# A change to a kernel

A Trainium2 kernel in raw Bass. Each change is traced through the code before it is run; then its result is given, and at the end why.

## The inputs

From the reference program:

~~~python
D_MODEL = 1024
BATCH = 1
SEQ = 256
DEPTH = 1
NSA_WIDTH = D_MODEL // 2
POOL_WIDTH = D_MODEL // 4
SGU_WIDTH = D_MODEL // 4
MIX_WIDTH = NSA_WIDTH + POOL_WIDTH + SGU_WIDTH
NSA_HEADS = 8
NSA_KV_GROUPS = 2
HEADS_PER_GROUP = NSA_HEADS // NSA_KV_GROUPS
HEAD_DIM = NSA_WIDTH // NSA_HEADS
KV_WIDTH = NSA_KV_GROUPS * HEAD_DIM
GATE_WIDTH = NSA_HEADS * 3
CMP_STRIDE = 16
CMP_LEN = 2 * CMP_STRIDE
CMP_HIDDEN = 2 * HEAD_DIM
SEL_BLOCK = 64
SEL_TOPK = 16
N_LOCAL_SEL = 2
SEL_RATIO = SEL_BLOCK // CMP_STRIDE
SEL_AGG = (1.0, 2.0, 2.0, 2.0, 1.0)
FORCE_SCORE = 1e9
WINDOW = 512
Q_BLOCK = 128
REL_BUCKETS = 32
REL_MAX_DIST = 1024
POOL_WINDOWS = (2, 4, 8, 16)
POOL_GROUPS = len(POOL_WINDOWS)
POOL_CH = POOL_WIDTH // POOL_GROUPS
SGU_GROUPS = 4
SGU_CH = SGU_WIDTH // SGU_GROUPS
SGU_CHUNK = 128
IN_WIDTHS = (NSA_WIDTH, KV_WIDTH, KV_WIDTH, KV_WIDTH, KV_WIDTH, KV_WIDTH, KV_WIDTH,
             GATE_WIDTH, POOL_WIDTH, SGU_WIDTH, SGU_WIDTH)
MEM_LEN = 256
def setup_inputs(seed=0):
    out = dict(first_inputs(seed))
    for name, value in second_inputs(seed + 1).items():
        if name != "x":
            out[name + "_2"] = value
    return out
def setup_inputs(seed=0):
    import zlib
    import numpy as np
    out = dict(_drawn_inputs(seed))
    spreads = {}
    factors = {'cmp_b1': 8.0,
     'cmp_b2': 8.0,
     'sgu_norm_b': 8.0,
     'conv_b': 6.794,
     'norm_mix_2': 5.807,
     'gdn_norm_2': 8.0,
     'dsa_q_norm_2': 8.0,
     'dsa_k_norm_2': 8.0,
     'conv_dw_b_2': 8.0,
     'conv_ln_g_2': 64.0,
     'conv_ln_b_2': 43.938,
     'norm_mem_2': 8.0,
     'norm_cross_2': 8.0,
     'xa_q_norm_2': 8.0,
     'xa_k_norm_2': 8.0,
     'norm_mlp_2': 15.185}
    for name, (base, spread) in spreads.items():
        noise = np.random.default_rng([zlib.crc32(name.encode()), seed]).standard_normal(out[name].shape)
        drawn = base * np.exp(spread * noise) if base else spread * noise
        out[name] = __import__('jax').numpy.asarray(drawn.astype(out[name].dtype))
    for name, factor in factors.items():
        out[name] = (out[name] * factor).astype(out[name].dtype)
    return out
~~~

## The kernel

This version passes the check below. Parts that the changes do not touch are left out, as marked.

~~~python
from contextlib import ExitStack
import numpy as np
import concourse.bass as bass
from concourse import mybir
F32 = mybir.dt.float32
F32R = mybir.dt.float32r
ALU = mybir.AluOpType
ACT = mybir.ActivationFunctionType
AX = mybir.AxisListType.X
P = 128
SEQ = 256
TT = SEQ // P
D = 1024
KD = D // P
# ... lines 15 to 23 left out
CMP_LEN = 32
# ... lines 25 to 27 left out
FFN = ((11 * D // 4) // 128) * 128
# ... lines 29 to 41 left out
MLP_UNITS = 4 * D // 256
# ... lines 43 to 57 left out
PAR, NPAR = columns([
    ("gains", 8 * KD), ("cmp_pos", 2 * CMP_PAIRS), ("cmp_b1", 2), ("cmp_w2", 128), ("cmp_b2k", 1),
# ... lines 60 to 65 left out
CON, NCON = columns([
    ("ident", 128), ("neg_half", 8), ("eps", 8), ("root_scale", 1), ("root_bias", 1), ("pick_col", 64),
# ... lines 68 to 72 left out
PAR_FIRST = PAR["gains"][1]
EPS_VALUES = [EPS, 64 * EPS, P * EPS, 0, 0, 0, 0, 0]
GAIN = {n: i for i, n in enumerate(["mix", "memkv", "mem", "ffn", "mix2", "mem2", "cross", "mlp"])}
def shape_constants():
# ... lines 77 to 84 left out
    put("ident", np.eye(P))
# ... lines 86 to 119 left out
WHOLE = ("q0", ("mk", 2), ("mk", 3), ("xq", 0), ("m1", 0))
SPLIT_INPUTS_2 = ("ug0", "ug1", "cq", "ck")
SPLIT_INPUTS = ("q0", "q1", "kcvc", "kskw", "vsvw", "pool", "u", "v")
SPLIT_PRODUCTS = ("mk", "mv", "out", "mq", "wo", "up", "down", "qkv", "z", "out2", "xq", "xwo", "m1", "m2")
SPLIT_STAGES = ("mix", "memkv", "mem", "ffn", "mix2", "cross", "mlp")
# ... lines 125 to 128 left out
MEM_DIM = D // MEM_HEADS
STATS = [(n, t) for n in ("mix", "memkv", "out_post", "mem", "mem2", "wo_post", "ffn", "down_post", "mix2", "cross", "mlp") for t in range(TT)] + [
    ("sgu", t) for t in range(TT)]
NSTAT = len(STATS)
def plan():
    tiles = []
    def norm(stage):
        tiles.extend(("normT", stage, t, half) for t in range(TT) for half in range(2))
# ... lines 137 to 144 left out
    tiles.extend(("mk", c) for c in range(2))
    tiles.extend(("cmp_pT", t) for t in range(TT))
    tiles.extend(("pT", t, h) for h in range(HEADS) for t in range(TT))
    tiles.append(("mk", 2))
    norm("mem")
    tiles.append(("mk", 3))
# ... lines 151 to 159 left out
    tiles.append(("xk", 0))
    norm("ffn")
    tiles.append(("xk", 1))
    tiles.extend(("up", j) for j in range(FFN_PAIRS))
    tiles.append(("cross_v", 0))
    norm("mix2")
    tiles.append(("cross_v", 1))
# ... lines 167 to 170 left out
    tiles.extend((("kk", 0), ("kk", 1), ("ln_var",), ("qk", 0), ("qk", 1)))
# ... lines 172 to 178 left out
    for n in range(NCHUNK):
# ... lines 180 to 186 left out
        elif n == 2:
            tiles.extend(("row_all", "xk", i) for i in range(2))
# ... lines 189 to 196 left out
    units += [("mk", 0), ("mk", 1)] + [("mv", c) for c in range(4)] + [("out", c) for c in MIX_ORDER]
    units += [("mq", 0), ("mk", 2), ("mk", 3)] + [("mq", c) for c in range(1, 4)] + [("wo", c) for c in range(4)]
    units += [("up", 0), ("xk", 0), ("xk", 1)]
# ... lines 200 to 204 left out
    units += ["ug0", ("xv", 0), ("xv", 1), "ug1", "cq", "ck", "ab"] + [("qkv", i) for i in range(6)] + [("z", 0), ("z", 1)]
# ... lines 206 to 218 left out
def block_kernel(nc, a, out):
    ctx = ExitStack()
    with ctx:
# ... lines 222 to 226 left out
        x = sb("x_res", [P, TT, D])
        xn = sb("x_normed", [P, TT, D])
        hT = sb("hT", [P, KD, SEQ])
        mixT = sb("mixT", [P, KD, SEQ])
        par = sb("par", [P, NPAR])
        con = sb("con", [P, NCON])
        post_gain = sb("post_gain", [P, D])
# ... lines 234 to 249 left out
        def cut(at, *shape):
            n = int(np.prod(shape))
            assert at + n <= ARENA
            v = arena[:, at:at + n]
            if len(shape) == 1:
                return v
            names = "abcd"[:len(shape)]
            return v.rearrange(f"p ({' '.join(names)}) -> p {' '.join(names)}", **dict(zip(names, shape)))
# ... lines 258 to 266 left out
        ident = conc("ident")
        gains = parc("gains").rearrange("p (s k) -> p s k", k=KD)
# ... lines 269 to 272 left out
        tile_full = sem("tile_full")
# ... lines 274 to 278 left out
        def bank(name):
            return banks[TILE[name] % NB]
        def full(name):
            return tile_full, TILE[name] + 1
        def drained(name):
            return tile_read[TILE[name] % NB], TILE[name] // NB + 1
        def reader(name):
            return tile_read[TILE[name] % NB]
# ... lines 287 to 292 left out
        def weights(name, *shape):
            v = ring[:, UNIT[name] % RING, :]
            n = int(np.prod(shape))
            names = "abcd"[:len(shape)]
            return v[:, 0:n].rearrange(f"p ({' '.join(names)}) -> p {' '.join(names)}", **dict(zip(names, shape)))
# ... lines 298 to 305 left out
        act_parts += [("mix", "out", c) for c in MIX_ORDER] + [("rows", "mem", t, half) for t in range(TT) for half in range(2)]
        act_parts += [("mix", "wo", c) for c in range(4)] + [("rows", "ffn", t, half) for t in range(TT) for half in range(2)]
        act_parts += [("rows", "mix2", t, half) for t in range(TT) for half in range(2)]
# ... lines 309 to 330 left out
        def loaded(name):
            return unit_loaded[UNIT[name] % RING], 16 * (UNIT[name] // RING + 1)
# ... lines 333 to 343 left out
        squares = sem("squares_summed")
        rstd_ready = sem("rstd_ready")
        normed = sem("x_normed_ready")
# ... lines 347 to 426 left out
        vm = cut(18432, TT, D)
        norm_target = {"mem": cut(24576, KD, SEQ), "mem2": mixT}
# ... lines 429 to 443 left out
        act_s = {"mix": (cut_split(12800, KD, SEQ), cut_split(24576, KD, SEQ)),
                 "memkv": (cut_split(24576, KD, SEQ), cut_split(3072, KD, SEQ)),
                 "mix2": (cut_split(24576, KD, SEQ), cut_split(7168, KD, SEQ))}
        act_s.update({stage: (at_rest[:, 0], at_rest[:, 1]) for stage in
                      ("out", "mem", "wo", "ffn", "out2", "cross", "xwo", "mlp")})
# ... lines 449 to 454 left out
        phases = ((SPLIT_INPUTS, (None, 20480, 8704)), (("mk", "mv"), (None, 20480)),
# ... lines 456 to 458 left out
        for kinds, slots in phases:
            phase_units = [u for u in split_units if (u if isinstance(u, str) else u[0]) in kinds]
            for i, u in enumerate(phase_units):
                at = slots[i % len(slots)]
                slot_of_unit[u] = extra_slot.rearrange("p (s n) -> p s n", s=2) if at is None else cut_split(at, 2, 2048)
# ... lines 464 to 502 left out
        exp_decay = hT[:, 0:GDN_HEADS, :]
        xv = post_gain[:, :].rearrange("p (s n) -> p s n", s=TT)
# ... lines 505 to 510 left out
        l2_sq = xn[:, :, :].rearrange("p t d -> p (t d)").rearrange("p (h t) -> p h t", h=8)
# ... lines 512 to 522 left out
        xk_sq = mixT[:, 0:4, :]
# ... lines 524 to 526 left out
        STATI = {n: i for i, n in enumerate(STATS)}
        def stat(name, j=0):
            c = 2 * STATI[name] + j
            return stats[:, c:c + 1]
        hT_free = {"mix": None, "memkv": full(("gates",)), "mem": acc_filled(("mv", 3)), "mem2": acc_filled(("out", 3)), "ffn": full(("mk", 3)),
                   "mix2": None, "cross": full(("abw",)), "mlp": full(("xq", 1))}
# ... lines 533 to 535 left out
        LAST_OF_UNIT.update({("xv", c): full(("cross_v", 1)) for c in range(2)})
# ... lines 537 to 562 left out
        def source(u):
# ... lines 564 to 575 left out
            wide = {"mk": "w_mk", "mq": "w_mq"}
# ... lines 577 to 579 left out
            if kind in tall:
                return (2, D), rows(a[tall[kind]], i)
# ... lines 582 to 587 left out
            if kind == "xk":
                return (KD, 256), cols(xa_wkv, 256 * i, 256)
            if kind == "xv":
# ... lines 591 to 595 left out
            return (2, D), rows(a[{"out2": "w_out2", "xwo": "xa_wo", "m2": "mlp_w2"}[kind]], i)
        block = ctx.enter_context(nc.Block())
        @block.sync
        def _(sp):
            def load(u):
# ... lines 601 to 604 left out
                shape, src = source(u)
                sp.dma_start(weights(u, *shape), src).then_inc(unit_loaded[i % RING], 16)
# ... lines 607 to 624 left out
        def _(pool):
# ... lines 626 to 630 left out
            def rstd(name, halves, n=D):
                pool.wait_ge(squares, STATI[name] + 1)
                if halves:
                    link(pool.tensor_tensor(stat(name), stat(name), stat(name, 1), ALU.add))
                link(pool.tensor_scalar(stat(name), stat(name), 1.0 / n, EPS, ALU.mult, ALU.add))
                pool.tensor_tensor(stat(name), stat(name), conc("neg_half")[:, 0:1], ALU.pow).then_inc(rstd_ready, 1)
            def load_post_gain(n):
# ... lines 638 to 640 left out
                pool.dma_start(post_gain[:, :], bass.AP(tensor=g.tensor, offset=g.offset, ap=[[0, P], [1, D]])).then_inc(gain_in, 16)
# ... lines 642 to 659 left out
            src, spare = pool_a, [pool_b, pool_c, pool_b, pool_c]
            for g, w in enumerate(POOL_WINDOWS):
                dst = spare[g]
# ... lines 663 to 669 left out
            for t in range(TT):
                pool.wait_ge(sgu_stat, t + 1)
                link(pool.tensor_scalar(stat(("sgu", t), 1), stat(("sgu", t), 1), EPS, None, ALU.add))
                link(pool.tensor_tensor(stat(("sgu", t), 1), stat(("sgu", t), 1), conc("neg_half")[:, 0:1], ALU.pow))
            for t in range(TT):
                link(pool.tensor_scalar(v_n[:, t, :], v_g[:, t, :], stat(("sgu", t)), stat(("sgu", t), 1),
# ... lines 676 to 679 left out
            for name in STATS:
# ... lines 681 to 684 left out
                if name in (("mem", 1), ("ffn", 1)):
                    load_post_gain(1 if name[0] == "mem" else 2)
# ... lines 687 to 691 left out
            def conv_taps(first, end):
                for w in range(first, end):
# ... lines 694 to 710 left out
            for t in range(TT):
                pool.tensor_copy(pair_of[t][:, :, 1, :], conc("block_eye").unsqueeze(1).broadcast_to([P, GDN_HEADS, CHUNK])
# ... lines 713 to 741 left out
        def _(act):
            chain = [0]
            def link(ins):
                chain[0] += 1
                ins.then_inc(act_chain, 1)
                act.wait_ge(act_chain, chain[0])
# ... lines 748 to 754 stand in the diff
                        link(ins)
                ins.then_inc(squares, 1)
            def drain(name, dst, src, func=ACT.Copy, **kw):
                act.wait_ge(*full(name))
                return act.activation(dst, src, func, **kw)
            split_done = [0]
            def high_parts(last):
                while split_done[0] < min(last + 1, len(split_units)):
                    i = split_done[0]
                    u = split_units[i]
                    act.wait_ge(*loaded(u))
                    if held_before[u] is not None:
                        act.wait_ge(*LAST_OF_UNIT[held_before[u]])
                    act.activation(slot_of(u)[:, 0, :], weights(u, 2048), ACT.Copy).then_inc(high_ready, 1)
                    split_done[0] += 1
            def high_rows(stage):
                for t in range(TT):
                    for half in range(2):
                        act.wait_ge(*drained(("normT", stage, t, half)))
                        act.activation(act_s[stage][0][:, 4 * half:4 * half + 4, P * t:P * t + P],
                                       norm_target.get(stage, hT)[:, 4 * half:4 * half + 4, P * t:P * t + P], ACT.Copy
# ... lines 776 to 789 left out
            act.wait_ge(*full(("normT", "mix", 1, 1)))
            act.dma_start(xn[:, :, :], a["mem"].rearrange("(t p) d -> p t d", p=P)).then_inc(mem_in, 16)
# ... lines 792 to 805 left out
            for t in range(TT):
                square(("memkv", t), [xn[:, t, :]])
# ... lines 808 to 819 left out
            high_parts(upto(("mk", 1)))
# ... lines 821 to 834 left out
            for c in range(2):
                high_parts(upto(("mv", 1)) + c)
                drain(("mk", c), kmT[:, 2 * c:2 * c + 2, :], halves(("mk", c))).then_inc(reader(("mk", c)), 1)
# ... lines 838 to 843 left out
            def high_mix(product, c, src, ready=None):
                if ready is not None:
# ... lines 846 to 850 left out
            for c in MIX_ORDER[:2]:
                high_mix("out", c, mixT[:, 2 * c:2 * c + 2, :])
# ... lines 853 to 864 left out
            post_squares("out", "out_post")
            next_squares("mem", 0)
            def drain_keys(c):
                drain(("mk", c), kmT[:, 2 * c:2 * c + 2, :], halves(("mk", c))).then_inc(reader(("mk", c)), 1)
            drain_keys(2)
            high_rows("mem")
            act.wait_ge(*full(("normT", "mem", 1, 1)))
            act.dma_start(xn[:, :, :], a["mem2"].rearrange("(t p) d -> p t d", p=P)).then_inc(mem2_in, 16)
# ... lines 873 to 876 left out
            for c in range(3):
# ... lines 878 to 880 left out
                if c == 0:
                    high_parts(upto(("mq", 3)))
                    act.wait_ge(mem2_in, 16)
                    for t in range(TT):
                        square(("mem2", t), [xn[:, t, :]])
                elif c == 1:
                    high_parts(upto(("wo", 0)))
                    for t in range(TT):
                        act.wait_ge(rstd_ready, STATI[("mem2", t)] + 1)
                        act.activation(xn[:, t, :], xn[:, t, :], ACT.Copy, scale=stat(("mem2", t))).then_inc(normed, 1)
# ... lines 891 to 905 left out
            next_squares("ffn", 2)
            def drain_cross_keys(c):
                drain(("xk", c), xkT[:, 2 * c:2 * c + 2, :], halves(("xk", c))).then_inc(reader(("xk", c)), 1)
            drain_cross_keys(0)
            high_rows("ffn")
# ... lines 911 to 936 left out
            next_squares("mix2", 4)
            def drain_cross_values(t):
                drain(("cross_v", t), xv[:, t, :], bank(("cross_v", t))[:, :]).then_inc(reader(("cross_v", t)), 1)
            drain_cross_values(0)
            high_rows("mix2")
# ... lines 942 to 971 left out
            for i in range(2):
                act.wait_ge(*drained(("xk", i)))
# ... lines 974 to 1072 left out
            for c in range(2):
                ins = act.activation(mixT[:, 6 + c, :], conv_y[:, c, :], ACT.Silu, scale=parc("ln_g")[:, c:c + 1],
                                     bias=parc("ln_b")[:, c:c + 1])
            ins.then_inc(conv_mix, 1)
            for n in range(NCHUNK):
# ... lines 1078 to 1080 left out
                if n == 0:
                    drain(("do",), mixT[:, 4:6, :], halves(("do",))).then_inc(reader(("do",)), 1)
                    act.wait_ge(*drained(("do",)))
                    act.wait_ge(conv_mix, 1)
                    for c in MIX_ORDER[:2]:
                        high_mix("out2", c, mixT[:, 2 * c:2 * c + 2, :])
# ... lines 1087 to 1093 left out
            for c in MIX_ORDER[2:]:
                high_mix("out2", c, mixT[:, 2 * c:2 * c + 2, :], drained(("row_all", "o", c)))
# ... lines 1096 to 1142 left out
        def _(dve):
# ... lines 1144 to 1148 left out
            def scale_rows(stage, src):
                for t in range(TT):
                    dve.wait_ge(rstd_ready, STATI[(stage, t)] + 1)
                    dve.tensor_scalar(xn[:, t, :], src(t), stat((stage, t)), None, ALU.mult).then_inc(normed, 1)
            def low_rows(stage, t, half):
                high, low = act_s[stage]
                at = slice(4 * half, 4 * half + 4), slice(P * t, P * t + P)
# ... lines 1156 to 1161 stand in the diff
                    dve.wait_ge(*free)
                pieces = [(t, half) for t in range(TT) for half in range(2)]
                for t, half in pieces:
                    name = ("normT", stage, t, half)
                    dve.wait_ge(*full(name))
                    g = gains[:, GAIN[stage], 4 * half:4 * half + 4].unsqueeze(2).broadcast_to([P, 4, P])
                    dve.tensor_tensor(to[:, 4 * half:4 * half + 4, P * t:P * t + P],
                                      bank(name)[:, :].rearrange("p (k t) -> p k t", k=4), g,
                                      ALU.mult).then_inc(reader(name), 1)
                if stage in SPLIT_STAGES and stage != "memkv":
                    for t, half in pieces:
                        low_rows(stage, t, half)
            split_done = [0]
            def low_parts(last):
                while split_done[0] < min(last + 1, len(split_units)):
# ... lines 1177 to 1179 left out
                    dve.tensor_tensor(slot[:, 1, :], weights(split_units[i], 2048), slot[:, 0, :], ALU.subtract
                                      ).then_inc(low_ready, 1)
                    split_done[0] += 1
            scale_rows("mix", lambda t: x[:, t, :])
            dve.wait_ge(first_params_in, 16)
            drain_norm("mix")
# ... lines 1186 to 1194 left out
            for kv in range(2):
                for g in range(GROUPS):
                    v = pairs[:, kv, g, :].rearrange("p (c j e) -> p j c e", j=8, e=2)
                    for hi in range(2):
                        ins = dve.tensor_tensor(blocks[:, kv, 8 * hi:8 * hi + 8, NCMP * g:NCMP * g + NCMP], v[:, :, hi:hi + NCMP, 0],
                                                pos[:, kv, 8 * hi:8 * hi + 8].unsqueeze(2).broadcast_to([P, 8, NCMP]), ALU.add)
            ins.then_inc(blocks_ready, 1)
            low_parts(upto("v"))
            scale_rows("memkv", lambda t: xn[:, t, :])
            drain_norm("memkv")
            for t in range(TT):
                dve.wait_ge(*drained(("v",)))
                link(dve.bn_stats(soft.rearrange("p t a h b -> p (t a h b)")[:, 6 * t:6 * t + 6], v_g[:, t, :]))
                dve.bn_aggr(stats[:, 2 * STATI[("sgu", t)]:2 * STATI[("sgu", t)] + 2],
# ... lines 1209 to 1219 left out
            for t in range(TT):
                first = P * t + P - CMP_LEN
                n = first // CMP_STRIDE + 1
                dve.tensor_copy(cmp_bias[:, t, :, 0:n], toeplitz[:, :, 0:first + 1:CMP_STRIDE][:, :, ::-1]
                                ).then_inc(cmp_biases, 1)
            dve.wait_ge(cmp_biases, 3)
            for t in range(TT):
# ... lines 1227 to 1239 left out
                dve.tensor_tensor(cmp_p[:, t, :, 0:NCMP], cmp_p[:, t, :, 0:NCMP],
                                  soft[:, t, 0, :, 0:1].broadcast_to([P, HEADS, NCMP]), ALU.add).then_inc(neg_max, 1)
# ... lines 1242 to 1252 left out
                for half in range(2):
                    low_rows("memkv", t, half)
                low_parts(upto(("mk", 0)) + t)
            name = ("pool_out",)
            dve.wait_ge(*full(name))
            dve.tensor_tensor(mixT[:, 4:6, :], bank(name)[:, :].rearrange("p (c t) -> p c t", c=2),
                              parc("pool_scale").unsqueeze(2).broadcast_to([P, 2, SEQ]), ALU.mult).then_inc(reader(name), 1)
            name = ("sgu_out",)
            dve.wait_ge(*full(name))
            for c in range(2):
                ins = dve.tensor_tensor(mixT[:, 6 + c, :].rearrange("p (t i) -> p t i", t=TT),
                                        bank(name)[:, SEQ * c:SEQ * c + SEQ].rearrange("p (t i) -> p t i", t=TT),
                                        parc("sgu_bias")[:, P * c:P * c + P].unsqueeze(1).broadcast_to([P, TT, P]), ALU.add)
# ... lines 1266 to 1268 left out
            dve.tensor_tensor(mixT[:, 6:8, :], mixT[:, 6:8, :], uT, ALU.mult).then_inc(mix_tail, 1)
            low_parts(upto(("mv", 0)))
            for t in range(TT):
# ... lines 1272 to 1277 left out
                dve.tensor_tensor(cmp_p[:, t, :, 0:NCMP], cmp_p[:, t, :, 0:NCMP],
                                  den[:, :, 0:1].broadcast_to([P, HEADS, NCMP]), ALU.mult).then_inc(weighed, 1)
                for h in range(HEADS):
                    dve.tensor_tensor(probs[t][h], probs[t][h],
                                      den[:, h, 1:3].unsqueeze(2).broadcast_to([P, 2, P * (t + 1)]), ALU.mult
# ... lines 1283 to 1294 left out
            for h in range(HEADS):
                if h in (2, 5):
                    low_parts(upto(("out", MIX_ORDER[int(h == 5)])))
                if h in (5, 7):
                    c = MIX_ORDER[int(h == 7)]
                    low_mix("out", c, mixT[:, 2 * c:2 * c + 2, :]).then_inc(acts_low, 1)
                if h == 4:
                    dve.wait_ge(heads_done, 1)
                elif h == 6:
# ... lines 1304 to 1311 left out
            def post_norm(product, stage, n_gain):
                dve.wait_ge(gain_in, 16 * n_gain)
                for t in range(TT):
                    dve.wait_ge(rstd_ready, STATI[(stage, t)] + 1)
                    for half in range(2):
                        c = slice(512 * half, 512 * half + 512)
                        dve.scalar_tensor_tensor(out=xn[:, t, c], in0=acc((product, 2 * t + half))[:, :],
                                                 scalar=stat((stage, t)), in1=post_gain[:, c], op0=ALU.mult,
                                                 op1=ALU.mult).then_inc(acc_read, 1)
                    dve.wait_ge(*acc_drained((product, 2 * t + 1)))
                    dve.tensor_tensor(x[:, t, :], x[:, t, :], xn[:, t, :], ALU.add).then_inc(x_done, 1)
                    dve.wait_ge(x_done, 2 * (n_gain - 1) + t + 1)
            for c in MIX_ORDER[2:]:
# ... lines 1325 to 1332 stand in the diff
            def memory_maxima(hp):
                for t in range(TT):
                    dve.wait_ge(*full(("ms", t, hp)))
                    dve.tensor_reduce(msoft[:, t, 0, 2 * hp:2 * hp + 2],
                                      bank(("ms", t, hp))[:, :].rearrange("p (h s) -> p h s", h=2), AX, ALU.max,
                                      negate=True).then_inc(neg_max, 1)
            def memory_weights(hp):
                for t in range(TT):
# ... lines 1341 to 1343 left out
                    dve.tensor_tensor(mprobs[t][:, 2 * hp:2 * hp + 2, :], mprobs[t][:, 2 * hp:2 * hp + 2, :],
                                      den.unsqueeze(2).broadcast_to([P, 2, SEQ]), ALU.mult).then_inc(weighed, 1)
# ... lines 1346 to 1359 left out
            memory_weights(1)
            memory_lows(0)
            memory_turned(0, 1)
            memory_lows(1)
            memory_turned(1, 1)
            low_parts(upto(("wo", 2)))
            for c in range(2, 4):
# ... lines 1367 to 1374 stand in the diff
                dve.wait_ge(tap2, j + 1)
                for s in (1, 2):
                    for g in range(2):
                        c = conv[j % 3][:, g, s:SEQ]
                        ins = dve.scalar_tensor_tensor(out=c, in0=bank(name)[:, SEQ * g:SEQ * g + SEQ - s],
                                                       scalar=cw[:, j, g, 2 - s:3 - s], in1=c, op0=ALU.mult, op1=ALU.add)
                    if s == 1:
# ... lines 1382 to 1390 left out
                                  ).then_inc(gated, 1)
            for j in range(FFN_PAIRS + 1):
                if j < FFN_PAIRS:
                    low_parts(min(upto(("up", j)) + ffn_ahead(j), last_down))
                    taps(j)
                    low_parts(min(before(("up", j + 1)) + ffn_ahead(j + 1), last_down))
                if j >= 1:
# ... lines 1398 to 1405 stand in the diff
            name = ("ug0",)
            dve.wait_ge(*full(name))
            dve.wait_ge(*drained(("ug1",)))
            dve.tensor_tensor(y_pad[:, :, CONV_TAPS - 1:CONV_TAPS - 1 + SEQ], bank(name)[:, :].rearrange("p (c t) -> p c t", c=2),
                              gate_s, ALU.mult).then_inc(reader(name), 1)
            dw = parc("conv_dw").rearrange("p (c w) -> p c w", c=2)
            dve.wait_ge(*drained(("ug0",)))
            def conv_taps(first, end):
                y = conv_y[:, 0, :]
                for w in range(first, min(end, CONV_TAPS)):
# ... lines 1416 to 1453 left out
            dve.tensor_tensor(by_chunk(last_less), by_chunk(dec)[:, :, CHUNK - 1:CHUNK].broadcast_to([4, NCHUNK, CHUNK]),
# ... lines 1455 to 1538 left out
            def col(t, kind):
                return gate_cols[:, t, kind, :].unsqueeze(2).broadcast_to([P, GDN_HEADS, P])
# ... lines 1541 to 1547 left out
                    dve.tensor_tensor(pair_of[t][:, :, 0, :] if kind == "kk" else qkT[t], blocks_of(name), gamma[t], ALU.mult
                                      ).then_inc(reader(name), 1)
# ... lines 1550 to 1559 left out
            def conv_scaled():
                dve.wait_ge(*drained(("ln_var",)))
                link(dve.reciprocal(conv_sq[:, 0, :], conv_sq[:, 0, :]))
                dve.tensor_tensor(conv_y, conv_y, conv_sq[:, 0:1, :].broadcast_to([P, 2, SEQ]), ALU.mult).then_inc(conv_norm, 1)
# ... lines 1564 to 1576 left out
            def sparse_weights(t):
# ... lines 1578 to 1580 left out
                dve.tensor_tensor(dprobs[t], dprobs[t], den.unsqueeze(2).broadcast_to([P, DSA_HEADS, P * (t + 1)]),
# ... lines 1582 to 1590 left out
            def cross_keys_scaled(i):
                name = ("row_all", "xk", i)
# ... lines 1593 to 1597 left out
            def signed(level):
                for t in range(TT):
                    name = ("y", level, t)
                    dve.wait_ge(*full(name))
                    dve.tensor_tensor(step_s[level % 2][t], blocks_of(name),
                                      signs[:, level, :].unsqueeze(1).broadcast_to([P, GDN_HEADS, CHUNK]), ALU.mult
# ... lines 1604 to 1628 left out
            for n in range(NCHUNK):
# ... lines 1630 to 1652 left out
                if n == 1:
                    for c in MIX_ORDER[:2]:
                        low_mix("out2", c, mixT[:, 2 * c:2 * c + 2, :]).then_inc(acts_low, 1)
                elif n == 2:
# ... lines 1657 to 1666 left out
            for i in range(2):
                name = ("row_all", "o", i)
                dve.wait_ge(*full(name))
                dve.tensor_tensor(mixT[:, 2 * i:2 * i + 2, :], zT[:, 2 * i:2 * i + 2, :],
                                  bank(name)[:, :].rearrange("p (c t) -> p c t", c=2), ALU.mult).then_inc(reader(name), 1)
            for c in MIX_ORDER[2:]:
                low_mix("out2", c, mixT[:, 2 * c:2 * c + 2, :]).then_inc(acts_low, 1)
# ... lines 1674 to 1682 left out
            scale_rows("cross", lambda t: x[:, t, :])
            drain_norm("cross")
# ... lines 1685 to 1698 left out
            def cross_weights(t, hp):
# ... lines 1700 to 1702 left out
                dve.tensor_tensor(xprobs[t][:, 2 * hp:2 * hp + 2, :], xprobs[t][:, 2 * hp:2 * hp + 2, :],
                                  den.unsqueeze(2).broadcast_to([P, 2, SEQ]), ALU.mult).then_inc(x_weighed, 1)
# ... lines 1705 to 1728 left out
            scale_rows("mlp", lambda t: x[:, t, :])
            drain_norm("mlp")
# ... lines 1731 to 1741 left out
        def _(pe):
            def open_tile(name):
                i = TILE[name]
                if i >= NB:
                    pe.wait_ge(tile_read[i % NB], i // NB)
                return banks[i % NB]
# ... lines 1748 to 1764 stand in the diff
                        pe.wait_ge(*drained(("normT", stage, t, half)))
            def wide(out, w, lo, n=P):
                for k in range(KD):
                    ins = pe.matmul(out, w[:, k, lo:lo + n], hT[:, k, :], start=(k == 0), stop=(k == KD - 1))
                return ins
            def tall(out, w, lo, n, t):
                for k in range(KD):
                    ins = pe.matmul(out, hT[:, k, P * t:P * t + P], w[:, k, lo:lo + n], start=(k == 0), stop=(k == KD - 1))
                return ins
            def pair_of_chunks(name, unit):
                ps = open_tile(name)
                pe.wait_ge(*loaded(unit))
                w = weights(unit, KD, 256)
                wide(ps[:, 0:SEQ], w, 0)
                wide(ps[:, SEQ:512], w, P).then_inc(tile_full, 1)
            def mem_keys(out, name, source, steps):
                w = weights(name, KD, 256)
                for i in steps:
                    c, k = i // KD, i % KD
                    ins = pe.matmul(out[:, SEQ * c:SEQ * c + SEQ], w[:, k, P * c:P * c + P], source[:, k, :],
                                    start=(k == 0), stop=(k == KD - 1))
                return ins
            def mem_keys_tile(name, source):
# ... lines 1788 to 1801 stand in the diff
                return ins
            def split_pair(name, stage, unit=None):
                ps = open_tile(name)
                unit = name if unit is None else unit
                pe.wait_ge(low_ready, SPLIT[unit] + 1)
                w = split_weights(unit, KD, 256)
                for c in range(2):
# ... lines 1809 to 1819 left out
            def split_steps(unit, first, last, lhs, steps):
                w = split_weights(unit, 2, D)
                for kk, t, half in steps:
                    ins = split_matmul(acc((unit[0], 2 * t + half))[:, :], lambda p: lhs(p, kk, t),
                                       lambda p: w[:, p, kk, 512 * half:512 * half + 512], first and kk == 0, last and kk == 1)
# ... lines 1825 to 1836 left out
            def split_product_unit(unit, first, last, lhs):
                pe.wait_ge(low_ready, SPLIT[unit] + 1)
                w = split_weights(unit, 2, D)
                for kk in range(2):
                    for t in range(TT):
                        for half in range(2):
                            ins = split_matmul(acc((unit[0], 2 * t + half))[:, :], lambda p: lhs(p, kk, t),
                                               lambda p: w[:, p, kk, 512 * half:512 * half + 512], first and kk == 0,
# ... lines 1845 to 1849 left out
            def split_last_units(unit_names, first, lhs, ready=None):
                for t in range(TT):
                    for n, unit in enumerate(unit_names):
                        if t == 0:
                            if ready is not None:
                                pe.wait_ge(*ready(n))
                            pe.wait_ge(low_ready, SPLIT[unit] + 1)
                        w = split_weights(unit, 2, D)
                        last = n == len(unit_names) - 1
                        for kk in range(2):
                            for half in range(2):
                                ins = split_matmul(acc((unit[0], 2 * t + half))[:, :], lambda p: lhs(n, p, kk, t),
                                                   lambda p: w[:, p, kk, 512 * half:512 * half + 512],
                                                   first and n == 0 and kk == 0, last and kk == 1)
# ... lines 1864 to 1883 left out
            norm_T("mix", 0)
# ... lines 1885 to 1897 left out
            pe.wait_ge(*loaded("gates"))
            for t in range(TT):
                ins = tall(ps[:, 24 * t:24 * t + 24], weights("gates", KD, 24), 0, 24, t)
# ... lines 1901 to 1904 left out
            norm_T("memkv", 2)
            ps = open_tile(("cmp_parts",))
            pe.wait_ge(blocks_ready, 1)
            for kv, u in enumerate(("cmp_w1k", "cmp_w1v")):
                pe.wait_ge(*loaded(u))
                w = weights(u, CMP_PAIRS, P)
# ... lines 1911 to 1968 left out
            for c in range(2):
                split_pair(("mk", c), "memkv")
# ... lines 1971 to 1974 left out
            for t in range(TT):
                pe.wait_ge(weighed, 1 + t * (HEADS + 1))
                ps = open_tile(("cmp_pT", t))
                for g in range(GROUPS):
                    ins = pe.transpose(ps[:, P * g:P * g + P],
                                       cmp_p[:, t, HG * g:HG * g + HG, :].rearrange("p h c -> p (h c)"), ident)
                ins.then_inc(tile_full, 1)
            def probs_T(h):
                for t in range(TT):
                    pe.wait_ge(weighed, 1 + t * (HEADS + 1) + h + 1)
                    ps = open_tile(("pT", t, h))
                    for j in range(2):
                        for s in range(t + 1):
                            at = P * (j * (t + 1) + s)
                            ins = pe.transpose(ps[:, at:at + P], probs[t][h][:, j, P * s:P * s + P], ident)
# ... lines 1990 to 2022 left out
            for t in range(TT):
                pe.wait_ge(acc_read, FILL[("out", 2 * t + 1)] - 3)
                for n, c in enumerate(early):
# ... lines 2026 to 2028 left out
                    w = split_weights(("out", c), 2, D)
# ... lines 2030 to 2032 left out
                                               lambda p: mix_part("out", p, c)[:, kk, P * t:P * t + P],
                                               lambda p: w[:, p, kk, 512 * half:512 * half + 512], n == 0 and kk == 0, False)
                    if t == TT - 1:
                        ins.then_inc(unit_spent, 1)
            split_last_units([("out", c) for c in pair], False,
                             lambda n, p, kk, t: act_s["out"][p][:, 2 * pair[n] + kk, P * t:P * t + P],
# ... lines 2039 to 2046 stand in the diff
            norm_T("mem2", 6)
            def memory_scores(hp):
                for t in range(TT):
                    ps = open_tile(("ms", t, hp))
                    for j in range(2):
                        h = 2 * hp + j
# ... lines 2053 to 2056 left out
            def memory_probs(hp):
                for t in range(TT):
                    pe.wait_ge(weighed, TT * (HEADS + 1) + 2 * hp + t + 1)
                    ps = open_tile(("mpT", t, hp))
                    for j in range(2):
                        for s in range(TT):
                            at = P * (2 * j + s)
                            ins = pe.transpose(ps[:, at:at + P], mprobs[t][:, 2 * hp + j, P * s:P * s + P], ident)
# ... lines 2065 to 2074 left out
            for c in range(2):
                pe.wait_ge(*drained(("mk", c)))
                pe.wait_ge(*drained(("mq", c)))
            memory_scores(0)
            split_pair(("mq", 3), "mem")
            memory_probs(0)
            for c in range(2, 4):
                pe.wait_ge(*drained(("mk", c)))
# ... lines 2083 to 2094 left out
                pe.wait_ge(*drained(("mpT", t, 1)))
            for c in range(2, 4):
                memory_mixed(c)
            pe.wait_ge(*low_there(("mix", "wo", 1)))
            split_product_unit(("wo", 1), False, False, wo_rows(1))
            split_last_units([("wo", c) for c in (2, 3)], False,
                             lambda n, p, kk, t: act_s["wo"][p][:, 2 * (2 + n) + kk, P * t:P * t + P],
# ... lines 2102 to 2109 stand in the diff
                    rows_split("ffn")
                if j < FFN_PAIRS:
                    split_pair(("up", j), "ffn")
                if j >= DOWN_LAG and j % 2 == 1:
                    i = (j - DOWN_LAG) // 2
                    pe.wait_ge(gated, 2 * i + 2)
                    if i == FFN_PAIRS // 2 - 1:
                        split_last_units([("down", i)], False,
                                         lambda n, p, kk, t: prod_s[(2 * i + kk) % 4][:, p, P * t:P * t + P])
# ... lines 2119 to 2127 stand in the diff
            split_pair(("cq",), "mix2", "cq")
            split_pair(("ck",), "mix2", "ck")
            ps = open_tile(("abw",))
            pe.wait_ge(*loaded("ab"))
            for t in range(TT):
                ins = tall(ps[:, 12 * t:12 * t + 12], weights("ab", KD, 12), 0, 12, t)
            ins.then_inc(tile_full, 1)
            ps = open_tile(("ab",))
            pe.wait_ge(*drained(("abw",)))
            for n in range(2):
                for t in range(TT):
                    at = SEQ * n + P * t
                    ins = pe.transpose(ps[0:4, at:at + P], ab_cols[:, t, 4 * n:4 * n + 4], ident)
# ... lines 2141 to 2160 left out
            split_pair(("qkv", 0), "mix2")
# ... lines 2162 to 2174 left out
            split_pair(("qkv", 1), "mix2")
            def pick_row(p, n=P):
                return ident[:, p:p + 1].broadcast_to([P, n])
# ... lines 2178 to 2186 left out
            def decay_differences(t):
                ps = open_tile(("ga", t))
                pe.matmul(ps[:, 0:SEQ].rearrange("p (h i) -> p h i", h=GDN_HEADS), ident,
                          conc("later").unsqueeze(1).broadcast_to([P, GDN_HEADS, CHUNK]), start=True, stop=False)
                for h in range(GDN_HEADS):
                    for half in range(2):
# ... lines 2193 to 2195 left out
                        ins = pe.matmul(o, dec, conc("neg_pick")[:, h:h + 1].broadcast_to([P, CHUNK]), start=False,
# ... lines 2197 to 2204 left out
            for t in range(TT):
                for kind in range(4):
                    at = 16 * t + 4 * kind
                    ins = pe.transpose(ps[:, at:at + 4], gate_rows[0:4, kind, P * t:P * t + P], ident[0:4, 0:4])
            ins.then_inc(tile_full, 1)
            for i in range(2, 6):
                split_pair(("qkv", i), "mix2")
# ... lines 2212 to 2225 left out
            split_pair(("z", 0), "mix2")
# ... lines 2227 to 2248 left out
            split_pair(("z", 1), "mix2")
# ... lines 2250 to 2260 left out
            def by_token(tag, src):
                for t in range(TT):
                    ps = open_acc((tag, t))
                    for h in range(GDN_HEADS):
                        ins = pe.transpose(ps[:, P * h:P * h + P], src[:, h, P * t:P * t + P], ident)
# ... lines 2266 to 2275 left out
            def sparse_probs(t):
                pe.wait_ge(d_weighed, t + 1)
                for par in range(2):
                    ps = open_acc(("dpT", 2 * t + par))
                    for j in range(2):
                        for s in range(t + 1):
                            at = P * (j * (t + 1) + s)
                            ins = pe.transpose(ps[:, at:at + P], dprobs[t][:, 2 * j + par, P * s:P * s + P], ident)
# ... lines 2284 to 2309 left out
            def out2_part(steps):
                for n, kk, t, half in out2_steps[:steps]:
# ... lines 2312 to 2317 left out
                    w = split_weights(("out2", c), 2, D)
# ... lines 2319 to 2322 left out
                del out2_steps[:steps]
# ... lines 2324 to 2333 left out
            for level in range(LEVELS):
# ... lines 2335 to 2351 left out
                elif level == 2:
# ... lines 2353 to 2366 left out
            for n in range(NCHUNK):
# ... lines 2368 to 2398 left out
                elif n == 2:
                    for i in range(2):
                        ps = open_tile(("row_all", "xk", i))
# ... lines 2402 to 2422 left out
            norm_T("cross", 12)
# ... lines 2424 to 2442 left out
            def cross_probs(t, hp):
                pe.wait_ge(x_weighed, 2 * hp + t + 1)
                ps = open_tile(("xpT", t, hp))
                for j in range(2):
                    for s in range(TT):
                        at = P * (2 * j + s)
                        ins = pe.transpose(ps[:, at:at + P], xprobs[t][:, 2 * hp + j, P * s:P * s + P], ident)
                ins.then_inc(tile_full, 1)
            def cross_mixed(c):
# ... lines 2452 to 2454 left out
                for j in range(2):
                    h = 2 * c + j
                    for s in range(TT):
                        ins = pe.matmul(ps[:, SEQ * j:SEQ * j + SEQ], xv[:, s, P * h:P * h + P], xprobsT[:, h, s, :],
# ... lines 2459 to 2462 left out
            for i in range(2):
                pe.wait_ge(*drained(("row_all", "xk", i)))
# ... lines 2465 to 2475 left out
            for t in range(TT):
                pe.wait_ge(*drained(("cross_v", t)))
            cross_mixed(0)
            cross_probs(0, 1)
            def xwo_steps(c, steps):
                return split_steps(("xwo", c), c == 0, c == 1,
                                   lambda p, kk, t: act_s["xwo"][p][:, 2 * c + kk, P * t:P * t + P], steps)
# ... lines 2483 to 2496 left out
            norm_T("mlp", 14)
            drained_norm("mlp")
            open_product("m2")
            for j in range(MLP_UNITS):
# ... lines 2501 to 2503 left out
                elif j < MLP_UNITS:
# ... lines 2505 to 2526 left out
def small_parameters(i):
# ... lines 2528 to 2530 left out
    both["gains"] = np.stack([by_partition(a(n), KD) for n in (
# ... lines 2532 to 2537 left out
    both["cmp_b2v"] = np.broadcast_to(np.tile(a("cmp_b2")[0, 1], GROUPS), (P, P))
# ... lines 2539 to 2542 left out
    both["sgu_g"] = np.broadcast_to(a("sgu_norm_g")[0], (P, 256))
    both["sgu_b"] = np.broadcast_to(a("sgu_norm_b")[0], (P, 256))
# ... lines 2545 to 2564 left out
def kernel(**inputs):
# ... lines 2566 to 2569 left out
    q = w_in[:, :512].reshape(D, GROUPS, HG, DK).transpose(0, 2, 1, 3).reshape(D, 512)
    kv = w_in[:, 768:1280].reshape(D, 2, 2, GROUPS * DK).transpose(0, 2, 1, 3).reshape(D, 512)
    w_up = i["w_up"][0].reshape(D, 2, FFN_PAIRS, P).transpose(0, 2, 1, 3).reshape(D, 2 * FFN)
    w2 = i["w_in_2"][0]
    w_in2 = np.concatenate([w2[:, :2048], w2[:, 2056:2504], w2[:, 2440:2504], w2[:, 2048:2056], w2[:, 2504:]], 1)
    arrays = {
        "x": i["x"][0], "mem": i["mem"][0], "params": small_parameters(i), "consts": shape_constants(),
# ... lines 2577 to 2589 left out
    out = nc.dram_tensor("out_x", (SEQ, D), F32, kind="ExternalOutput").ap()
    block_kernel(nc, args, out)
    r = run_bass_kernel_spmd(nc, [feed], core_ids=[0])
    return r.results[0]["out_x"].reshape(1, SEQ, D)
~~~

## The check

Each version is built for the chip and then run in the instruction-level simulator with its race detector on. The run must end, and the outputs must be finite and agree with the reference within bounds. A version can fail by a data race, a semaphore race, a deadlock, NaN or inf, wrong values, a read of memory that it has not written, or a refusal by the build. The simulator fills memory that was never written with NaN and refuses most reads of bytes that still belong to an earlier tile.

## Change 1, to the kernel above

~~~diff
--- before.py
+++ after.py
@@ -748,7 +748,11 @@
             def square(name, views):
                 if STATI[name]:
                     act.wait_ge(squares, STATI[name])
-                spare = cut(0, D) if name[0] in ("out_post", "mem") else hT.rearrange("p k t -> p (k t)")
+                spare = hT.rearrange("p k t -> p (k t)")
+                if name[0] in ("out_post", "mem"):
+                    spare = cut(0, D)
+                elif name[0] in ("ffn", "mix2"):
+                    spare = xn[:, name[1], :]
                 for j, v in enumerate(views):
                     ins = act.activation(spare[:, 0:v.shape[-1]], v, ACT.Square, accum_out=stat(name, j))
                     if j < len(views) - 1:
@@ -1156,6 +1160,23 @@
                 dve.wait_ge(*high_there(("rows", stage, t, half)))
                 dve.tensor_tensor(low[:, *at], norm_target.get(stage, hT)[:, *at], high[:, *at], ALU.subtract
                                   ).then_inc(acts_low, 1)
+            def norm_by_token_tile(stage):
+                to = norm_target.get(stage, hT)
+                if hT_free[stage] is not None:
+                    dve.wait_ge(*hT_free[stage])
+                for t in range(TT):
+                    dve.wait_ge(rstd_ready, STATI[(stage, t)] + 1)
+                    dve.tensor_scalar(xn[:, t, :], x[:, t, :], stat((stage, t)), None, ALU.mult).then_inc(normed, 1)
+                    for half in range(2):
+                        name = ("normT", stage, t, half)
+                        dve.wait_ge(*full(name))
+                        g = gains[:, GAIN[stage], 4 * half:4 * half + 4].unsqueeze(2).broadcast_to([P, 4, P])
+                        dve.tensor_tensor(to[:, 4 * half:4 * half + 4, P * t:P * t + P],
+                                          bank(name)[:, :].rearrange("p (k t) -> p k t", k=4), g,
+                                          ALU.mult).then_inc(reader(name), 1)
+                for t in range(TT):
+                    for half in range(2):
+                        low_rows(stage, t, half)
             def drain_norm(stage):
                 free, to = hT_free[stage], norm_target.get(stage, hT)
                 if free is not None:
@@ -1325,8 +1346,7 @@
                 low_mix("out", c, acc(("o", c))[:, :].rearrange("p (c t) -> p c t", c=2)).then_inc(acc_read, 1)
             low_parts(upto(("mq", 1)))
             post_norm("out", "out_post", 1)
-            scale_rows("mem", lambda t: x[:, t, :])
-            drain_norm("mem")
+            norm_by_token_tile("mem")
             low_parts(upto(("mq", 3)))
             drain_norm("mem2")
             low_parts(upto(("wo", 0)))
@@ -1367,8 +1387,7 @@
                 memory_lows(c)
             low_parts(upto(("up", 1)))
             post_norm("wo", "wo_post", 2)
-            scale_rows("ffn", lambda t: x[:, t, :])
-            drain_norm("ffn")
+            norm_by_token_tile("ffn")
             cw = parc("conv_w").rearrange("p (j g w) -> p j g w", g=2, w=3)
             def taps(j):
                 name = ("up", j)
@@ -1398,8 +1417,7 @@
                     gate_times_value(j - 1)
             low_parts(upto("ug0"))
             post_norm("down", "down_post", 3)
-            scale_rows("mix2", lambda t: x[:, t, :])
-            drain_norm("mix2")
+            norm_by_token_tile("mix2")
             low_parts(upto("ug1"))
             link(dve.memset(y_pad[:, :, 0:CONV_TAPS - 1], 0.0))
             low_parts(upto("cq"))
@@ -1748,17 +1766,19 @@
             def keep_clock_up(ps, steps):
                 for _ in range(steps):
                     pe.matmul(ps[:, :], ident, con[:, 0:512], start=True, stop=True)
+            def rows_T(stage, first, t):
+                pe.wait_ge(normed, first + t + 1)
+                for half in range(2):
+                    ps = open_tile(("normT", stage, t, half))
+                    for k in range(4):
+                        c = P * (4 * half + k)
+                        ins = pe.transpose(ps[:, P * k:P * k + P], xn[:, t, c:c + P], ident)
+                    ins.then_inc(tile_full, 1)
             def norm_T(stage, first):
                 if stage in WARM_BEFORE:
                     keep_clock_up(open_tile(("normT", stage, 0, 0)), WARM_BEFORE[stage])
                 for t in range(TT):
-                    pe.wait_ge(normed, first + t + 1)
-                    for half in range(2):
-                        ps = open_tile(("normT", stage, t, half))
-                        for k in range(4):
-                            c = P * (4 * half + k)
-                            ins = pe.transpose(ps[:, P * k:P * k + P], xn[:, t, c:c + P], ident)
-                        ins.then_inc(tile_full, 1)
+                    rows_T(stage, first, t)
             def drained_norm(stage):
                 for t in range(TT):
                     for half in range(2):
@@ -1788,14 +1808,20 @@
                 ps = open_tile(name)
                 pe.wait_ge(*loaded(name))
                 mem_keys(ps, name, source, range(2 * KD)).then_inc(tile_full, 1)
-            def cross_values(t):
-                ps = open_tile(("cross_v", t))
-                for i in range(2):
-                    pe.wait_ge(*loaded(("xv", i)))
-                    for kk in range(4):
-                        ins = pe.matmul(ps[:, :], mixT[:, 4 * i + kk, P * t:P * t + P], weights(("xv", i), 4, 512)[:, kk, :],
-                                        start=(i == 0 and kk == 0), stop=(i == 1 and kk == 3))
-                ins.then_inc(tile_full, 1)
+            def norm_T_and_keys(stage, first, name, source):
+                rows_T(stage, first, 0)
+                ps = open_tile(name)
+                pe.wait_ge(*loaded(name))
+                mem_keys(ps, name, source, range(0, 4))
+                rows_T(stage, first, 1)
+                mem_keys(ps, name, source, range(4, 2 * KD)).then_inc(tile_full, 1)
+            def cross_values(t, ps, steps):
+                for i in steps:
+                    if i % 4 == 0:
+                        pe.wait_ge(*loaded(("xv", i // 4)))
+                    ins = pe.matmul(ps[:, :], mixT[:, i, P * t:P * t + P], weights(("xv", i // 4), 4, 512)[:, i % 4, :],
+                                    start=(i == 0), stop=(i == KD - 1))
+                return ins
             def split_matmul(out, lhs, rhs, start, stop):
                 for n, (p, q) in enumerate(((0, 0), (0, 1), (1, 0))):
                     ins = pe.matmul(out, lhs(p), rhs(q), start=(start and n == 0), stop=(stop and n == 2))
@@ -2039,8 +2065,7 @@
                              lambda n: low_there(("mix", "out", pair[n])))
             drained_norm("memkv")
             mem_keys_tile(("mk", 2), hT)
-            norm_T("mem", 4)
-            mem_keys_tile(("mk", 3), hT)
+            norm_T_and_keys("mem", 4, ("mk", 3), hT)
             rows_split("mem")
             for c in range(3):
                 split_pair(("mq", c), "mem")
@@ -2102,8 +2127,7 @@
                              lambda n: low_there(("mix", "wo", 2 + n)))
             drained_norm("mem2")
             mem_keys_tile(("xk", 0), mixT)
-            norm_T("ffn", 8)
-            mem_keys_tile(("xk", 1), mixT)
+            norm_T_and_keys("ffn", 8, ("xk", 1), mixT)
             open_product("down")
             for j in range(FFN_PAIRS + DOWN_LAG):
                 if j == 0:
@@ -2119,9 +2143,12 @@
                     else:
                         split_product_unit(("down", i), i == 0, False,
                                            lambda p, kk, t: prod_s[(2 * i + kk) % 4][:, p, P * t:P * t + P])
-            cross_values(0)
-            norm_T("mix2", 10)
-            cross_values(1)
+            cross_values(0, open_tile(("cross_v", 0)), range(KD)).then_inc(tile_full, 1)
+            rows_T("mix2", 10, 0)
+            ps = open_tile(("cross_v", 1))
+            cross_values(1, ps, range(0, 2))
+            rows_T("mix2", 10, 1)
+            cross_values(1, ps, range(2, KD)).then_inc(tile_full, 1)
             rows_split("mix2")
             split_pair(("ug0",), "mix2", "ug0")
             split_pair(("ug1",), "mix2", "ug1")
~~~

### Trace

1. Hunks in order.
 - `square`: the throwaway output for "ffn" and "mix2" moves from hT to `xn[:, name[1], :]`. "out_post" and "mem" keep `cut(0, D)`.
 - New DVE helper `norm_by_token_tile`: touches xn, x, stats, gains, the normT banks, hT or the mem target, through `low_rows` also act_s, and semaphores normed, tile_full, tile_read, rstd_ready, acts_high, acts_low and that of `hT_free`.
 - Three DVE call sites (mem, ffn, mix2) use it instead of `scale_rows` and `drain_norm`.
 - PE: `rows_T` is split out of `norm_T`.
 - PE: `norm_T_and_keys` is added and `cross_values` takes `(t, ps, steps)`.
 - PE call sites: mk 3, xk 1 and cross_v 1 are interleaved with the transposes.

2. Square, shapes. `spare[:, 0:v.shape[-1]]` with spare [128, 1024] fits a row of x. Only names ("ffn", t) and ("mix2", t) take the branch, so t indexes TT=2 correctly.

3. Square, hazards on xn. Does ACT overwrite xn[:, t, :] while the residual add still reads it? `post_norm` writes xn[:, t, c], then does `dve.tensor_tensor(x[:, t, :], x[:, t, :], xn[:, t, :], ALU.add).then_inc(x_done, 1)`. The square reads x[:, t, :], so it needs that increment. The body of `next_squares` is left out; its offsets 2 and 4 match `2 * (n_gain - 1)` for gains 2 and 3. For ffn t=0 the needed x_done is 3, whose instruction is the reader of xn[0]. DVE's t=1 pass then writes only xn[1]. The WAR is ordered by the same increment that the RAW on x needs.

4. Square against the new scaling. DVE writes xn[:, t, :] after `dve.wait_ge(rstd_ready, STATI[(stage, t)] + 1)`. Pool increments that after `pool.wait_ge(squares, STATI[name] + 1)`, and squares is incremented by the final ACT instruction of that row. So ACT write to xn[t], squares, Pool, rstd_ready, DVE write is a chain. While ACT squares t=1 into xn[1], DVE scales and PE reads xn[0]; the rows are disjoint.

5. Why hT had to leave: DVE now fills hT columns of t=0 while ACT may still be squaring t=1. With spare in xn this does not meet. For "mem" the spare is `cut(0, D)`, arena columns 0..1023, and the target is `cut(24576, KD, SEQ)`, 24576..26623; disjoint. The post squares of wo and down still go to hT, but `post_norm` waits rstd_ready for both t before the helper starts, so those writes are complete.

6. Waits moved in the helper. `hT_free` is now awaited before the scaling, where previously it came after. Can that close a cycle? For mem it is `acc_filled(("mv", 3))`, which PE issues before the out product. For ffn it is `full(("mk", 3))`, incremented in PE's mem stage, long before the wo product. mix2 has None. Each condition is met without PE's transposes of the stage that waits for it, so nothing circular arises.

7. mix2 and hT. Who read hT before? ACT `high_rows("ffn")` and DVE `low_rows("ffn")`. The latter waits `high_there(("rows", ...))`, so ACT's reads precede later DVE work, and DVE's own reads are earlier on an in-order queue with high_ready and rstd waits in between. The up matmuls read the split copies. The dropped ACT write to hT removes a hazard.

8. normed counts. mix gives 1..2, memkv 3..4, mem 5..6, mem2 (ACT) 7..8, ffn 9..10, mix2 11..12. `rows_T("mem", 4, 0)` waits 5 and t=1 waits 6; ffn waits 9 and 10; `rows_T("mix2", 10, ...)` waits 11 and 12. ACT's mem2 increments come after the DMA that waits `full(("normT", "mem", 1, 1))`, therefore after 6. No mixed increments.

9. tile_full order. `full(name)` is a count in plan order: mk 2, four normT mem tiles, mk 3. New PE order of increments: t0h0, t0h1, then mk 3 begins without an increment (`mem_keys(ps, name, source, range(0, 4))`), t1h0, t1h1, and finally mk 3. The increments match the plan. The same holds for xk 1 and cross_v 1. The mem2 load into xn still waits for t1h1, after which no transpose reads xn.

10. Banks and a possible deadlock. Let t0h0 be index i; then mk 3 is i+4. NB is left out; the four accumulators per product suggest NB=4. With four, mk 3 falls in t0h0's bank and `open_tile` waits for tile_read of t0h0. Who supplies it? DVE drains t0h0 and t0h1 inside its t=0 trip, before waiting rstd for t=1. So PE proceeds, then opens t1h0 (i+2) and t1h1 (i+3). t1h1 shares with mk 2 (i-1), which ACT drains in `drain_keys(2)` after the mem squares; these need only x_done. Had the old DVE order stayed it would also have drained only after t=1's scaling, which did not need PE. For ffn, t1h1 shares with xk 0, drained by `drain_cross_keys(0)`; for mix2 with cross_v 0, drained by `drain_cross_values(0)`; both follow squares that do not need t=1 transposes. No cycle.

11. Does an open accumulation in mk 3's bank survive the transposes? Per the Trainium skill's PSUM page, first_mm clears bits only over its own bank and quadrants. The transposes between go to i+2 and i+3, other banks for NB=4. Steps 0..3 are c=0, k=0..3 with start at k=0; steps 4..15 finish c=0 with k=4..7, then c=1 starts. c=0 is complete when c=1 clears the bits. Correct.

12. `cross_values(1, ...)`: steps 0,1 wait loaded xv 0 at i=0; steps 2..7 wait xv 1 at i=4; start at 0, stop at 7. `weights(("xv", i // 4), 4, 512)[:, i % 4, :]` with `mixT[:, i, ...]` equals the former 4*i+kk. t=0 uses range(8) and increments once.

13. Source data. mk 3 reads hT, holding memkv, while DVE writes mem to the arena target; xk 1 and cross_v read mixT while DVE writes hT. No source is overwritten mid-group. post_gain, which is xv, is written by ACT only after the mix2 squares, themselves after DVE's last `post_norm` read, by x_done.

14. `low_rows` in the helper runs after both trips; it waits for ACT's `high_rows`, which waits for each drained piece. All three stages are in SPLIT_STAGES, so the old path made the same calls. Any keep_clock_up for these stages is skipped, which carries no data. `rows_split` still follows.

15. Weighing. No fault was found in the printed lines; left out are NB, `next_squares` and Pool's gain loading. The riskiest new access is ACT's Square into xn[:, t, :], closed by x_done before it and rstd_ready after it; next is opening mk 3 on t0h0's bank, closed by DVE's per-t drain. The forecast is a pass.

Verdict before the run: it passes the check (chance of passing: 88 in 100).

### Result

The version passed the check.

## Why change 1 passed

A near version failed with a data race:

~~~text
RaceCondition: Single-core race (core 0)
WRITE(hT) without proper synchronization with prior op WRITE(hT) which is Activation instruction #139, but this WRITE is only synchronized with Activation instructions through #138.
Prior Instruction I-944 : ACT Activation wait:S[squares_summed]>=13 out=[dt.float32@hT_set:[[2048, 128], [1, 1024]], dt.float32@stats_set+26:[[48, 128], [1, 1]]] in=[dt.float32@x_res_set+1024:[[2048, 128], [1, 1024]], 0, 1, 0] func=ActivationFunctionType.Square  update:S[squares_summed]++1
[cut]
~~~

From that version to this one:

~~~diff
--- before.py
+++ after.py
@@ -749,5 +749,9 @@
                 if STATI[name]:
                     act.wait_ge(squares, STATI[name])
-                spare = cut(0, D) if name[0] in ("out_post", "mem") else hT.rearrange("p k t -> p (k t)")
+                spare = hT.rearrange("p k t -> p (k t)")
+                if name[0] in ("out_post", "mem"):
+                    spare = cut(0, D)
+                elif name[0] in ("ffn", "mix2"):
+                    spare = xn[:, name[1], :]
                 for j, v in enumerate(views):
                     ins = act.activation(spare[:, 0:v.shape[-1]], v, ACT.Square, accum_out=stat(name, j))
~~~

The easiest place to break is t=0 of `norm_by_token_tile("ffn")`. The helper drains t=0 into hT after waiting for that row's statistic and not for row 1's. By the printed STATS, ("ffn", 0) is 12 and ("ffn", 1) is 13, so the DVE wait is `rstd_ready` at 13, and Pool's statistic for it waits `squares` at 13. Neither covers the Square of ("ffn", 1).

The near version sent that Square's throwaway output to hT. Its message names I-944: wait `squares_summed` >= 13, input x_res+1024 (row 1), statistic at stats+26 (2*13), output hT. The other write is synchronized with ACT only through #138, likely the Square of ("ffn", 0). The unnamed writer is likely the DVE multiply into hT for t=0.

Here `spare = xn[:, name[1], :]` moves the output to the row's own slice. The helper writes that slice only after `dve.wait_ge(rstd_ready, STATI[(stage, t)] + 1)`, which covers this very Square. In the earlier kernel, `scale_rows` waited for both rows before `drain_norm` wrote hT.

The rule, from code and message: two writes by different engines to the same bytes of one buffer need a wait that covers the earlier one. The same overlap at mix2 without the edit is likely, not run.

On a chip. No chip run of this version is shown, and a pass in the simulator leaves that open.

The trace in hindsight. The forecast was right. Steps 4 and 5 decided it: step 5 names the overlap of the t=0 drain with the t=1 Square, and step 4 the chain through squares and rstd_ready that makes xn safe. The message confirms the overlap of step 5; the pass bears out the chain of step 4. Step 10 and the bank part of step 11 rest on a guessed NB of 4. Steps 3, 10 and 13 lean on the left-out `next_squares`, and step 7 on waits not printed. The pass settles, for the simulator, the doubts about a cycle in `open_tile` and about the x_done ordering; it does not print NB. Recounted: normed 5 and 6, 9 and 10, 11 and 12; x_done 3 for ffn row 0.

To carry over. When a loop over all rows followed by a drain becomes row by row, check every scratch output of another engine that shares the drain's target: a wait for row 0 no longer covers that engine's work on row 1.
